# A change to a kernel

A Trainium2 kernel in raw Bass. Each change is traced through the code before it is run; then its result is given, and at the end why.

## The inputs

From the reference program:

~~~python
D_MODEL = 1024
BATCH = 1
SEQ = 256
DEPTH = 2
CHUNK = 64
N_A = DEPTH // 2
N_B = DEPTH - N_A
EPS = 1e-6
POOL_WINDOWS = (2, 4, 8, 16)
N_POOL = len(POOL_WINDOWS)
POOL_GD = D_MODEL // N_POOL
N_HEADS = 8
QK_NOPE = 128
QK_ROPE = 64
V_DIM = 128
Q_RANK = 384
KV_RANK = 256
ROPE_THETA = 10000.0
ATTN_SCALE = 1.0 / math.sqrt(QK_NOPE + QK_ROPE)
Q_BLOCK = 128
N_GROUPS = 4
EXPERTS_PER_GROUP = 8
N_EXPERTS = N_GROUPS * EXPERTS_PER_GROUP
TOP_K = 2
D_EXPERT = 512
ROW_BLOCK = 256
RMS_EPS = 1e-6
D_FF = 2816
DA_HEADS = 4
DA_HEAD_DIM = 64
DA_V_DIM = 2 * DA_HEAD_DIM
DA_WIDTH = DA_HEADS * DA_V_DIM
ML_HEADS = 4
ML_QK_DIM = 64
ML_V_DIM = 128
ML_WIDTH = ML_HEADS * ML_V_DIM
ML_CONV = 4
ML_QK_COLS = 2 * ML_HEADS * ML_QK_DIM
MIX_WIDTH = DA_WIDTH + ML_WIDTH
COLS = (DA_HEADS * 2 * DA_HEAD_DIM, DA_HEADS * 2 * DA_HEAD_DIM, DA_WIDTH,
        ML_QK_COLS, ML_WIDTH, ML_WIDTH, 2 * ML_HEADS)
SPLIT_IDX = tuple(int(s) for s in np.cumsum(COLS)[:-1])
def setup_inputs(seed=0):
    out = dict(first_inputs(seed))
    for name, value in second_inputs(seed + 1).items():
        if name != "x":
            out[name + "_2"] = value
    return out
def setup_inputs(seed=0):
    import zlib
    import numpy as np
    out = dict(_drawn_inputs(seed))
    spreads = {}
    factors = {'kv_norm': 5.195, 'q_norm': 8.0, 'router_group_b': 5.728, 'ml_conv_b_2': 7.256}
    for name, (base, spread) in spreads.items():
        noise = np.random.default_rng([zlib.crc32(name.encode()), seed]).standard_normal(out[name].shape)
        drawn = base * np.exp(spread * noise) if base else spread * noise
        out[name] = __import__('jax').numpy.asarray(drawn.astype(out[name].dtype))
    for name, factor in factors.items():
        out[name] = (out[name] * factor).astype(out[name].dtype)
    return out
~~~

## The kernel

This version passes the check below. Parts that the changes do not touch are left out, as marked.

~~~python
import math
from contextlib import ExitStack
import numpy as np
import concourse.bass as bass
from concourse import mybir
F32 = mybir.dt.float32
F32R = mybir.dt.float32r
U32 = mybir.dt.uint32
ALU = mybir.AluOpType
ACT = mybir.ActivationFunctionType
AX = mybir.AxisListType
EPS = 1e-6
NS = 7
# ... lines 14 to 46 left out
EARLY = 2
STAGES = ["pool", "moe0", "mla", "moe1", "ffn00", "mix0", "ffn01", "ffn10", "mix1", "ffn11"]
# ... lines 49 to 57 stand in the diff
    def up(self):
        self.n += 1
        return self.sem
# ... lines 61 to 96 left out
def ring_of():
    out, at, held, count = {}, 0, {}, [0] * NS
# ... lines 99 to 111 left out
def lam_init(l):
    return 0.8 - 0.6 * math.exp(-0.3 * l)
def end_unit(stage):
    return min([u for u in UNIT.values() if u > UNIT[stage]] + [UNITS])
def build(nc, W):
    with ExitStack() as ctx:
# ... lines 118 to 128 left out
        RING = sb("RING", [128, HOME, SLOT])
        X = sb("X", [128, 2, 1024])
        XS = sb("XS", [128, 2, 1024])
        HT = sb("HT", [128, 8, 256])
        CS = sb("CS", [128, NCST])
# ... lines 134 to 136 left out
        JK = sb("JK", [128, 1024])
# ... lines 138 to 143 left out
        HTH = sb("HTH", [128, 2, 8, 128], F32R, at=place["HT"])
        HTL = sb("HTL", [128, 2, 8, 128], F32R, at=place["XS"])
# ... lines 146 to 150 left out
        PS = ctx.enter_context(nc.psum_tensor("PS", [128, 8, 512], F32))
# ... lines 152 to 161 left out
        s_hi, s_lo, s_unit = sem("s_hi"), sem("s_lo"), sem("s_unit")
# ... lines 163 to 175 left out
        (s_tq, s_sw, s_qr, s_sc, s_pm, s_mx, s_ex, s_pw, s_pt3, s_ptc, s_pv, s_oh, s_ol) = (
            sem(n) for n in ("s_tq", "s_sw", "s_qr", "s_sc", "s_pm", "s_mx", "s_ex", "s_pw", "s_pt3", "s_ptc", "s_pv", "s_oh",
                             "s_ol"))
# ... lines 179 to 186 left out
        RINGS = ring_of()
        def cs(name, p=128):
            o, w = CST[name]
            return CS[0:p, o:o + w]
        def ve(name):
            o, w = VEC[name]
            return VE[:, o:o + w]
# ... lines 194 to 198 left out
        def slab(name):
            return slot_view(RINGS[name][0])
# ... lines 201 to 218 left out
        def al(n, of=None):
            w[0] += n
            assert w[0] <= 13440, w[0]
            return (WK if of is None else of)[:, w[0] - n:w[0]]
        mo.S = al(2048).rearrange("p (b n) -> p b n", b=2)
# ... lines 224 to 255 left out
        ml.TQ = al(512).rearrange("p (k n) -> p k n", k=2)
        ml.R2 = al(256)
        P0 = al(1280)
        ml.P = P0[:, 0:1152].rearrange("p (k n) -> p k n", k=3)
# ... lines 260 to 266 left out
        mx = Area()
        w[0] = 0
        mx.DQ = al(1024).rearrange("p (h n) -> p h n", h=4)
        mx.DK = al(1024).rearrange("p (h n) -> p h n", h=4)
        mx.DV = al(1024).rearrange("p (b n) -> p b n", b=2)
        mx.QK = al(4 * 260).rearrange("p (c n) -> p c n", c=4)
# ... lines 273 to 279 stand in the diff
        mx.UT = al(8).rearrange("p (b h) -> p b h", b=2)
        mx.NT = al(8).rearrange("p (b h) -> p b h", b=2)
        mx.LT = al(8)
        mx.T1 = al(512)
        mx.R2 = al(256)
# ... lines 285 to 291 stand in the diff
            return SPLIT[:, RINGS["unit", u][0], z, 0:a * n].rearrange("p (a n) -> p a n", a=a)
        def unit_pair(u):
            return unit_part(u, 0), unit_part(u, 1)
# ... lines 295 to 303 left out
        def pair(v):
            return v.rearrange("p (b n) -> p b n", b=2)
        def load_slab(sp, name):
            s, _, before = RINGS[name]
# ... lines 308 to 310 left out
            dst = RING[:, s, 2048:2048 + width] if name[0] == "unit" else slot_view(s)[:, 0:width]
# ... lines 312 to 361 left out
        def pool_program(po):
            own = Own(s_p)
            def inverse_rms(out, ss, n, after, times, done):
                q = times ** -2.0
                po.wait_ge(*after)
                po.tensor_scalar(out, ss, q / n, q * EPS, ALU.mult, ALU.add).then_inc(own.up(), 1)
                po.wait_ge(own.sem, own.n)
                po.tensor_tensor(out, out, MH[:, 0:out.shape[1]], ALU.pow).then_inc(done, 1)
# ... lines 370 to 388 left out
            for b in range(2):
                inverse_rms(SM[:, 12 + b:13 + b], SM[:, b:b + 1], 1024, (s_sq, 8 + b + 1), 1.0, s_frs)
# ... lines 391 to 400 stand in the diff
                    if j + 1 < len(SECOND):
                        norm(5 + j, b)
        def three(pe, out, left, right, start, stop):
            (lh, ll), (rh, rl) = left, right
            pe.matmul(out, ll, rh, start=start, stop=False)
            pe.matmul(out, lh, rl, start=False, stop=False)
            return pe.matmul(out, lh, rh, start=False, stop=stop)
# ... lines 408 to 416 left out
            def out(g):
                pe.wait_ge(s_pht, g + 1)
                for b in range(2):
                    o = PS[:, 4 + 2 * b + g // 2, (g % 2) * 256:(g % 2) * 256 + 256]
                    pe.matmul(o, HT[:, 2 * g, b * 128:b * 128 + 128], PW[:, 2 * g, :], start=True, stop=False)
                    pe.matmul(o, HT[:, 2 * g + 1, b * 128:b * 128 + 128], PW[:, 2 * g + 1, :], start=False,
                              stop=True).then_inc(s_po, 1)
# ... lines 424 to 438 left out
        def pe_turn(pe, stage, src, rows_done, then):
            base, ident = turn_base(stage), CS[0:128, 0:128]
# ... lines 441 to 495 left out
            def gate_rows(g):
                pe.wait_ge(s_xe, 16 * l + 2 * g + 2)
                pe.wait_ge(s_G, 4 * l + (2 if g == 0 else 4))
                pe.transpose(PS[:, 3, 0:128], mo.G[:, 0, g * 128:g * 128 + 128], ident)
                pe.transpose(PS[:, 3, 128:256], mo.G[:, 1, g * 128:g * 128 + 128], ident).then_inc(s_grt, 1)
# ... lines 501 to 727 left out
            def rotate(r):
                pe.wait_ge(s_tq, r + 1)
                pe.matmul(PS[:, 6 + r % 2, 256:512], cs("swap"), ml.TQ[:, r % 2, :], start=True,
                          stop=True).then_inc(s_sw, 1)
# ... lines 732 to 845 left out
        def both(c):
            return HTH[:, :, c, :], HTL[:, :, c, :]
# ... lines 848 to 898 left out
        def pe_mix(pe, stage, after):
            l, j = int(stage[3]), SECOND.index(stage)
            u0, ident = UNIT[stage], CS[0:128, 0:128]
            for b in range(2):
                pe_rows(pe, stage, b)
            def gates():
                pe.wait_ge(s_gwl, l + 1)
                for z in range(2):
                    for c in range(8):
                        o = 8 * c + 4 * z
# ... lines 909 to 939 stand in the diff
                for b in range(2):
                    pe.transpose(PS[:, 0, b * 4:b * 4 + 4], mx.U[0:4, b * 128:b * 128 + 128], CS[0:4, 0:4])
                    t = pe.transpose(PS[:, 0, 8 + b * 4:12 + b * 4], mx.NEM[0:4, b * 128:b * 128 + 128], CS[0:4, 0:4])
                t.then_inc(s_gp, 1)
            def decays(h):
                dp, ch = 64 * (h % 2), h // 2
# ... lines 946 to 1096 stand in the diff
            pe_moe(pe, 0)
            pe_mla(pe)
            pe_moe(pe, 1)
            pe_block(pe, "ffn00", 0)
            for j, stage in enumerate(SECOND):
                after = (lambda: pe_block(pe, SECOND[j + 1], 0)) if j + 1 < len(SECOND) else None
# ... lines 1103 to 1106 left out
        def scalar_program(ac):
            junk = [None]
            def square(src, total, done, view=None, scale=1.0):
                if junk[0]:
                    ac.wait_ge(*junk[0])
                n = int(np.prod(src.shape[1:]))
                dst = JK[:, 0:n] if view is None else view
                ac.activation(dst, src, ACT.Square, scale=scale, accum_out=total).then_inc(done[0], 1)
                junk[0] = done
            def hi(u):
                ac.wait_ge(*landed(("unit", u)))
                ac.activation(unit_part(u, 0), loaded(u), ACT.Copy).then_inc(s_hi, 1)
# ... lines 1119 to 1132 left out
            def halves(stage, b):
                base, gain = turn_base(stage) + 4 * b, ve(f"ng{stage[3]}{dict(ffn0=0, mix=2, ffn1=4)[stage[0:3] + stage[4:]]}")
                for c in range(8):
                    if c % 2 == 0:
                        ac.wait_ge(s_tp, base + c // 2 + 1)
                    ac.activation(HTH[:, b, c, :], PS[:, 4 + c // 2, (c % 2) * 128:(c % 2) * 128 + 128], ACT.Copy,
                                  scale=gain[:, c:c + 1]).then_inc(s_hth, 1)
# ... lines 1140 to 1322 left out
                def scores(h):
                    p = ml.P[:, h % 3, :]
                    m, s = SM[:, 32 + 2 * (h % 3):34 + 2 * (h % 3)], SM[:, 40 + 2 * (h % 3):42 + 2 * (h % 3)]
                    ac.wait_ge(s_mx, 2 * h + 2)
                    for i, (a, z) in enumerate(((0, 128), (128, 384))):
                        ac.activation(p[:, a:z], p[:, a:z], ACT.Exp, bias=m[:, i:i + 1],
                                      accum_out=s[:, i:i + 1]).then_inc(s_ex, 1)
# ... lines 1330 to 1359 left out
            def ffn(stage):
# ... lines 1361 to 1373 left out
                def gated(f):
# ... lines 1375 to 1380 left out
                    ac.activation(HFH[:, f, :], ff.VV[:, f % 2, :], ACT.Copy).then_inc(s_hfh, 1)
# ... lines 1382 to 1392 left out
            def mix(stage):
# ... lines 1394 to 1406 stand in the diff
                        p, q = mx.P[:, h % 2, d, :], 4 * (h % 2) + 2 * d
# ... lines 1408 to 1411 left out
                def probs(h):
                    q = 4 * (h % 2)
                    s = SM[:, 40 + q:44 + q]
                    ac.wait_ge(s_mrc, 4 * l + h + 1)
                    for i, (a, z) in enumerate(((0, 128), (128, 384))):
                        ac.activation(mx.P[:, h % 2, 1, a:z], mx.P[:, h % 2, 1, a:z], ACT.Copy,
                                      scale=s[:, 2 + i:3 + i]).then_inc(s_mp1, 1)
                def weights(h):
# ... lines 1420 to 1438 stand in the diff
                def sums(h):
                    ac.wait_ge(s_ym, 4 * l + h + 1)
                    for b in range(2):
                        square(mx.YM[:, b, h * 128:h * 128 + 128], mx.SSM[:, 2 * h + b:2 * h + b + 1],
                               (s_nsq, 8 * l + 2 * h + b + 1))
                ac.activation(GWH[:, :], ve(f"gw{l}"), ACT.Copy).then_inc(s_gwh, 1)
                for b in range(2):
                    ac.wait_ge(*((s_unit, u0 + 2) if b else (s_r0, 2 * j + 1)))
                    ac.activation(mx.DV[:, b, :], PS[:, 2 * b, :], ACT.Copy).then_inc(s_dv, 1)
                    hi(u0 + 5 + 2 * b)
                    ac.wait_ge(*((s_unit, u0 + 4) if b else (s_r0, 2 * j + 2)))
                    ac.activation(mx.MV[:, b, :, 0:128], PS[:, 2 * b + 1, :].rearrange("p (h n) -> p h n", h=4),
                                  ACT.Copy).then_inc(s_mvc, 1)
                    if b == 0:
                        hi(u0 + 6)
                ac.wait_ge(s_gv, 6 * l + 1)
                ac.activation(mx.LT[:, 2:4], mx.LT[:, 0:2], ACT.Exp).then_inc(s_gx, 1)
                ac.wait_ge(s_gv, 6 * l + 4)
# ... lines 1457 to 1519 stand in the diff
            mla()
# ... lines 1521 to 1532 left out
        def vector_program(dv):
# ... lines 1534 to 1536 left out
            def lo(u):
                dv.wait_ge(s_hi, u + 1)
                dv.tensor_tensor(unit_part(u, 1), loaded(u), unit_part(u, 0).bitcast(F32), ALU.subtract).then_inc(s_lo, 1)
# ... lines 1540 to 1542 left out
            def halves(stage, b):
                gain = ve(f"ng{stage[3]}{dict(ffn0=0, mix=2, ffn1=4)[stage[0:3] + stage[4:]]}")
                at = 16 * SECOND.index(stage) + 8 * b
# ... lines 1546 to 1871 left out
                    dv.scalar_tensor_tensor(p, PS[:, h % 2, 0:384], ATT, cs("mask"), ALU.mult, ALU.add).then_inc(s_pm, 1)
# ... lines 1873 to 1940 left out
            def mix(stage):
                l, u0, gb = int(stage[3]), UNIT[stage], ve(f"gb{stage[3]}")
                cos, sin, r4 = cs("cos"), cs("sin"), slice(0, 4)
                dv.memset(mx.QK[:, :, 0:3], 0.0).then_inc(own.up(), 1)
# ... lines 1945 to 1957 stand in the diff
                    for d in range(2):
                        p, q = mx.P[:, h % 2, d, :], 4 * (h % 2) + 2 * d
# ... lines 1960 to 1966 stand in the diff
                            dv.tensor_reduce(SM[:, 32 + q + i:33 + q + i], p[:, a:z], AX.X, ALU.max,
                                             negate=True).then_inc(s_mx, 1)
                def probs(h):
# ... lines 1970 to 1975 left out
                    for i, (a, z) in enumerate(((0, 128), (128, 384))):
# ... lines 1977 to 1998 stand in the diff
                    if h >= 2:
# ... lines 2000 to 2004 left out
                def decayed(h):
                    e = mx.E[h % 2]
                    dv.wait_ge(s_mxe, 4 * l + h + 1)
                    dv.wait_ge(s_mqk, 4 * l + h + 1)
                    dv.scalar_tensor_tensor(e, PS[:, 1, 0:384], 0.125, e, ALU.mult, ALU.mult).then_inc(s_mem, 1)
                    dv.wait_ge(s_mem, 4 * l + h + 1)
                    for a in (0, 256):
                        dv.tensor_tensor(e[:, a:a + 128], e[:, a:a + 128], cs("caus"), ALU.mult).then_inc(s_mce, 1)
                def sums(h):
# ... lines 2014 to 2022 left out
                    dv.reciprocal(dn, dn).then_inc(own.up(), 1)
# ... lines 2024 to 2033 stand in the diff
                lv = mx.LR.rearrange("p (a k n) -> p a k n", a=2, k=2)
# ... lines 2035 to 2037 left out
                dv.tensor_reduce(mx.LT[:, 0:2], lv[:, :, 0, :], AX.X, ALU.add).then_inc(s_gv, 1)
# ... lines 2039 to 2042 left out
                dv.tensor_scalar(mx.GI[r4, :], PS[0:4, 4, 0:256], gb[r4, 0:1], None, ALU.add).then_inc(s_gv, 1)
                dv.tensor_scalar(mx.GF[r4, :], PS[0:4, 4, 256:512], gb[r4, 1:2], None, ALU.add).then_inc(s_gv, 1)
                dv.wait_ge(s_gv, 6 * l + 3)
# ... lines 2046 to 2048 left out
                dv.scalar_tensor_tensor(mx.GF[r4, :], mx.GF[r4, :], 0.0, mx.T5[r4, :], ALU.min,
                                        ALU.subtract).then_inc(own.up(), 1)
                dv.tensor_tensor(mx.LT[:, 4:5], mx.LT[:, 2:3], mx.LT[:, 3:4], ALU.subtract).then_inc(own.up(), 1)
# ... lines 2052 to 2054 left out
                dv.tensor_scalar(mx.LT[:, 4:5], mx.LT[:, 4:5], lam_init(l), None, ALU.add).then_inc(own.up(), 1)
                settle()
                dv.tensor_tensor(mx.U[r4, :], mx.GI[r4, :], mx.FC[r4, :], ALU.subtract).then_inc(own.up(), 1)
                settle()
                dv.tensor_tensor_scan(mx.MM[r4, :], mx.U[r4, :], mx.U[r4, :], 0.0, ALU.max,
                                      ALU.bypass).then_inc(own.up(), 1)
                settle()
# ... lines 2062 to 2120 stand in the diff
            moe(1)
# ... lines 2122 to 2134 left out
        def _(sp):
            sync_program(sp)
        @block.tensor
        def _(pe):
            tensor_program(pe)
        @block.vector
        def _(dv):
            vector_program(dv)
        @block.scalar
        def _(ac):
            scalar_program(ac)
        @block.gpsimd
        def _(po):
# ... lines 2148 to 2164 left out
    co, si = np.cos(ang), np.sin(ang)
# ... lines 2166 to 2174 left out
    for g, win in enumerate((2, 4, 8, 16)):
# ... lines 2176 to 2214 left out
def in_slabs(a):
    def slab(w):
        n = w.ndim
        w = w.reshape(*w.shape[:-2], w.shape[-2] // 128, 128, w.shape[-1])
        w = w.transpose(*range(n - 2), n - 1, n - 2, n)
        return np.ascontiguousarray(w.reshape(*w.shape[:-2], -1))
    return {"pool_w": slab(a["pool_w"][0].reshape(1024, 256)), "w_gate": slab(a["w_gate"]), "w_up": slab(a["w_up"]),
            "w_down": slab(a["w_down"]), "units": in_units(a, slab)}
def in_units(a, slab):
# ... lines 2224 to 2227 left out
    parts = [slab(a["w_dkv"][:, 0:256]), np.concatenate([key, key], 2), slab(down[0:512]), slab(down[512:1024]),
# ... lines 2229 to 2232 left out
    for stage in SECOND:
        l = int(stage[3])
        if stage[:3] == "ffn":
            win, wout = a["ffn_w_in_2"][l, int(stage[4])], a["ffn_w_out_2"][l, int(stage[4])]
            parts += [slab(win[512 * s:512 * s + 512, o:o + 512]) for o in (0, 2816) for s in range(2)]
            for f in range(512, 2816, 256):
                parts += [slab(win[:, f:f + 256]), slab(win[:, 2816 + f:3072 + f])]
            parts += [slab(wout[256 * s:256 * s + 256]) for s in range(11)]
# ... lines 2241 to 2249 stand in the diff
        units[u, :, 0:w.shape[1]] = w
# ... lines 2251 to 2271 left out
~~~

## The check

Each version is built for the chip and then run in the instruction-level simulator with its race detector on. The run must end, and the outputs must be finite and agree with the reference within bounds. A version can fail by a data race, a semaphore race, a deadlock, NaN or inf, wrong values, a read of memory that it has not written, or a refusal by the build. The simulator fills memory that was never written with NaN and refuses most reads of bytes that still belong to an earlier tile.

## Change 1, to the kernel above

~~~diff
--- before.py
+++ after.py
@@ -49,9 +49,7 @@
 SECOND = ["ffn00", "mix0", "ffn01", "ffn10", "mix1", "ffn11"]
 UNIT = {"mla": 0, "ffn00": 14, "mix0": 47, "ffn01": 63, "ffn10": 96, "mix1": 129, "ffn11": 145}
 UNITS = 178
-HEAD_BANK = [5, 6, 7, 4]
-HEADS = [("q", 0), ("q", 1), ("k", 0), ("k", 1), ("q", 2), ("q", 3), ("k", 2), ("k", 3)]
-KEY_AT = [2, 3, 6, 7]
+HEAD_BANK = [5, 4]
 class Own:
     def __init__(self, sem):
         self.sem, self.n = sem, 0
@@ -273,7 +271,9 @@
         mx.CO = al(1024).rearrange("p (c n) -> p c n", c=4)
         mx.MV = al(8 * 129).rearrange("p (b h n) -> p b h n", b=2, h=4)
         mx.SO = al(1024).rearrange("p (b n) -> p b n", b=2)
-        mx.GI, mx.GF, mx.FC, mx.U, mx.MM, mx.NEM, mx.T5 = (al(256) for _ in range(7))
+        mx.G4 = al(1024)
+        mx.GI, mx.GF, mx.FC, mx.U = (mx.G4[:, 256 * z:256 * z + 256] for z in range(4))
+        mx.MM, mx.NEM, mx.T5 = (al(256) for _ in range(3))
         mx.P = al(4 * 384).rearrange("p (k c n) -> p k c n", k=2, c=2)
         mx.AT = al(768).rearrange("p (k n) -> p k n", k=2)
         mx.LR = SM[:, 256:512]
@@ -285,7 +285,7 @@
         mx.TQ = mx.T1.rearrange("p (k n) -> p k n", k=2)
         mx.YD = al(1024).rearrange("p (b n) -> p b n", b=2)
         mx.YM = mx.QK.rearrange("p c n -> p (c n)")[:, 0:1024].rearrange("p (b n) -> p b n", b=2)
-        mx.E = [mx.P[:, 0, 0, :], mx.P[:, 1, 0, :]]
+        mx.E = [mx.G4[:, 0:384], mx.G4[:, 512:896]]
         mx.SSD, mx.RSD, mx.SSM, mx.RSM = (SM[:, 80 + 8 * z:88 + 8 * z] for z in range(4))
         def unit_part(u, z):
             a, n = SHAPES[u]
@@ -391,10 +391,12 @@
             for j, stage in enumerate(SECOND):
                 if stage[:3] == "mix":
                     l = int(stage[3])
+                    for z in range(2):
+                        inverse_rms(mx.RSD[:, 4 * z:4 * z + 4], mx.SSD[:, 4 * z:4 * z + 4], 128, (s_ysq, 8 * l + 4 * z + 4),
+                                    1.0 - lam_init(l), s_yrs)
                     for h in range(4):
                         inverse_rms(mx.RSM[:, 2 * h:2 * h + 2], mx.SSM[:, 2 * h:2 * h + 2], 128,
                                     (s_nsq, 8 * l + 2 * h + 2), 1.0, s_nrs)
-                    inverse_rms(mx.RSD, mx.SSD, 128, (s_ysq, 8 * l + 8), 1.0 - lam_init(l), s_yrs)
                 for b in range(2):
                     inverse_rms(SM[:, 6 + b:7 + b], SM[:, 4 + b:5 + b], 1024, (s_psq, 2 * j + b + 1),
                                 post_place(stage)[2], s_prs)
@@ -909,31 +911,35 @@
                         t = three(pe, pair(PS[0:4, 4, z * 256:z * 256 + 256]), (GWH[:, o:o + 4], GWL[:, o:o + 4]), both(c),
                                   c == 0, c == 7)
                 t.then_inc(s_gp, 1)
-            def column(h):
-                u = u0 + 4 + h // 2
-                hi, lo = unit_pair(u)
-                o = 128 * (h % 2)
-                pe.wait_ge(s_lo, u + 1)
-                if h == 3:
-                    pe.wait_ge(s_gv, 6 * l + 3)
-                for c in range(8):
-                    t = three(pe, pair(PS[:, HEAD_BANK[h], 0:256]), (hi[:, c, o:o + 128], lo[:, c, o:o + 128]), both(c),
-                              c == 0, c == 7)
-                t.then_inc(s_unit if h % 2 else s_mc, 1)
             def head(i):
-                u = u0 + 6 + i // 2
+                u = u0 + 4 + i // 2
                 hi, lo = unit_pair(u)
                 o = 128 * (i % 2)
                 pe.wait_ge(s_lo, u + 1)
-                pe.wait_ge(*((s_qkc, 4 * l + i + 1) if i < 4 else (s_qr, 4 + 8 * l + i - 3)))
+                if i == 1:
+                    pe.wait_ge(s_gv, 6 * l + 3)
+                elif i >= 2:
+                    pe.wait_ge(s_qr, 4 + 8 * l + i - 1)
                 for c in range(8):
-                    t = three(pe, pair(PS[:, HEAD_BANK[i % 4], 0:256]), (hi[:, c, o:o + 128], lo[:, c, o:o + 128]), both(c),
+                    t = three(pe, pair(PS[:, HEAD_BANK[i % 2], 0:256]), (hi[:, c, o:o + 128], lo[:, c, o:o + 128]), both(c),
                               c == 0, c == 7)
                 t.then_inc(s_unit if i % 2 else s_mq, 1)
             def rotate(i):
                 pe.wait_ge(s_tq, 4 + 8 * l + i + 1)
-                pe.matmul(PS[:, HEAD_BANK[i % 4], 256:512], cs("swap"), mx.TQ[:, i % 2, :], start=True,
+                pe.matmul(PS[:, HEAD_BANK[i % 2], 256:512], cs("swap"), mx.TQ[:, i % 2, :], start=True,
                           stop=True).then_inc(s_sw, 1)
+            def column(i):
+                u = u0 + 8 + i // 2
+                hi, lo = unit_pair(u)
+                o = 128 * (i % 2)
+                pe.wait_ge(s_lo, u + 1)
+                if i == 0:
+                    pe.wait_ge(s_unc, 2 * l + 2)
+                    pe.wait_ge(s_dv, 2 * l + 2)
+                    pe.wait_ge(s_mvc, 2 * l + 2)
+                for c in range(8):
+                    t = three(pe, pair(PS[:, i, 0:256]), (hi[:, c, o:o + 128], lo[:, c, o:o + 128]), both(c), c == 0, c == 7)
+                t.then_inc(s_unit if i % 2 else s_mc, 1)
             def to_tokens():
                 pe.wait_ge(s_gx, 4 * l + 4)
                 pe.wait_ge(s_dv, 2 * l + 1)
@@ -946,151 +952,153 @@
                 if h:
                     pe.wait_ge(s_mmin, 8 * l + 2 * h)
                 else:
-                    pe.wait_ge(s_unc, 2 * l + 2)
                     pe.wait_ge(s_gv, 6 * l + 6)
+                    pe.wait_ge(s_qkc, 4 * l + 4)
                 pe.matmul(PS[:, 0, 0:256], cs("sel")[0:4, h * 128:h * 128 + 128], mx.MM[0:4, :], start=True, stop=True)
                 pe.matmul(PS[:, 0, 256:384], cs("sel")[0:4, h * 128:h * 128 + 128], mx.MM[0:4, 128:256], start=True,
                           stop=True).then_inc(s_mdm, 1)
                 if h:
                     pe.wait_ge(s_mem, 4 * l + h)
                 else:
-                    pe.wait_ge(s_mvc, 2 * l + 1)
                     pe.wait_ge(s_cos, 4 * l + 4)
-                pe.matmul(PS[:, 1, 0:256], mx.CO[dp:dp + 64, 2 + ch, 0:128], mx.CO[dp:dp + 64, ch, :], start=True, stop=True)
-                pe.matmul(PS[:, 1, 256:384], mx.CO[dp:dp + 64, 2 + ch, 128:256], mx.CO[dp:dp + 64, ch, 128:256], start=True,
-                          stop=True).then_inc(s_mqk, 1)
+                k, q = mx.CO[dp:dp + 64, 2 * ch + 1, :], mx.CO[dp:dp + 64, 2 * ch, :]
+                pe.matmul(PS[:, 1, 0:256], k[:, 0:128], q, start=True, stop=True)
+                pe.matmul(PS[:, 1, 256:384], k[:, 128:256], q[:, 128:256], start=True, stop=True).then_inc(s_mqk, 1)
             def sums(h):
                 e, bo = mx.E[h % 2], 2 + h % 2
                 pe.wait_ge(s_mce, 8 * l + 2 * h + 2)
                 if h >= 2:
                     pe.wait_ge(s_ym, 4 * l + h - 1)
                 else:
-                    pe.wait_ge(s_dv, 2 * l + 2)
-                    pe.wait_ge(s_mvc, 2 * l + 2)
                     pe.wait_ge(s_mv1, l + 1)
                 pe.matmul(PS[:, bo, 0:129], e[:, 0:128], mx.MV[:, 0, h, :], start=True, stop=True)
                 pe.matmul(PS[:, bo, 129:258], e[:, 128:256], mx.MV[:, 0, h, :], start=True, stop=False)
                 pe.matmul(PS[:, bo, 129:258], e[:, 256:384], mx.MV[:, 1, h, :], start=False, stop=True).then_inc(s_ms, 1)
             def scores(h):
-                pe.wait_ge(s_qr, 4 + 8 * l + max(KEY_AT[h] + 1, 6))
+                pe.wait_ge(s_qr, 4 + 8 * l + 2 * h + 2)
                 for d in range(2):
                     if h:
                         pe.wait_ge(s_pm, 8 + 8 * l + 2 * (h - 1) + d + 1)
+                    if h >= 2:
+                        pe.wait_ge(*((s_yd0, 4 * l + h - 1) if d else (s_ptc, 8 + 4 * l + h - 1)))
                     for i in range(2):
-                        o = PS[:, 5 + d, 0:128] if i == 0 else PS[:, 5 + d, 128:384]
+                        o = PS[:, 6 + d, 0:128] if i == 0 else PS[:, 6 + d, 128:384]
                         t = pe.matmul(o, mx.DQ[64 * d:64 * d + 64, h, i * 128:i * 128 + 128],
                                       mx.DK[64 * d:64 * d + 64, h, 0:128 + 128 * i], start=True, stop=True)
                     t.then_inc(s_sc, 1)
             def weights(h):
                 pe.wait_ge(s_mw, 8 * l + 2 * h + 2)
-                if h:
-                    pe.wait_ge(s_ptc, 8 + 4 * l + h)
-                else:
-                    pe.wait_ge(s_qr, 4 + 8 * l + 7)
+                if h < 3:
+                    pe.wait_ge(s_pm, 8 + 8 * l + 2 * h + 3)
                 for i in range(3):
-                    t = pe.transpose(PS[:, 7, i * 128:i * 128 + 128], mx.P[:, h % 2, 0, i * 128:i * 128 + 128], ident)
+                    t = pe.transpose(PS[:, 6, i * 128:i * 128 + 128], mx.P[:, h % 2, 0, i * 128:i * 128 + 128], ident)
                 t.then_inc(s_pt3, 1)
             def outs(h):
                 a = mx.AT[:, h % 2, :]
                 pe.wait_ge(s_ptc, 8 + 4 * l + h + 1)
-                if h == 0:
-                    pe.wait_ge(s_qr, 4 + 8 * l + 8)
-                else:
-                    pe.wait_ge(s_yd0, 4 * l + h)
+                if h < 3:
+                    pe.wait_ge(s_pm, 8 + 8 * l + 2 * h + 4)
                 v0, v1 = mx.DV[:, 0, h * 128:h * 128 + 128], mx.DV[:, 1, h * 128:h * 128 + 128]
-                pe.matmul(PS[:, 4, 0:128], a[:, 0:128], v0, start=True, stop=True)
-                pe.matmul(PS[:, 4, 128:256], a[:, 128:256], v0, start=True, stop=False)
-                pe.matmul(PS[:, 4, 128:256], a[:, 256:384], v1, start=False, stop=True).then_inc(s_pv, 1)
-            def last_rows(u, b):
+                pe.matmul(PS[:, 7, 0:128], a[:, 0:128], v0, start=True, stop=True)
+                pe.matmul(PS[:, 7, 128:256], a[:, 128:256], v0, start=True, stop=False)
+                pe.matmul(PS[:, 7, 128:256], a[:, 256:384], v1, start=False, stop=True).then_inc(s_pv, 1)
+            def gate_rows(k, b):
+                u = u0 + 10 + k
                 hi, lo = unit_pair(u)
                 pe.wait_ge(s_lo, u + 1)
-                if u == u0 + 10:
-                    pe.wait_ge(s_ym, 4 * l + 3 + b)
+                if k == 0:
+                    pe.wait_ge(s_qr, 4 + 8 * l + 8)
                 for cc in range(4):
-                    c = 4 * (u - u0 - 10) + cc
-                    t = three(pe, PS[:, 2 + b, :], (HTH[:, b, c, :], HTL[:, b, c, :]), (hi[:, cc, :], lo[:, cc, :]),
+                    c = 4 * k + cc
+                    t = three(pe, PS[:, 4 + b, :], (HTH[:, b, c, :], HTL[:, b, c, :]), (hi[:, cc, :], lo[:, cc, :]),
                               c == 0, c == 7)
                 if b:
                     t.then_inc(s_unit, 1)
-            def turn_heads(src, bank):
+            def turn_attention(z):
+                pe.wait_ge(s_ydn, 2 * l + z + 1)
+                pe.wait_ge(*((s_yd0, 4 * l + 4) if z else (s_ptc, 8 + 4 * l + 4)))
+                for i in range(2):
+                    for b in range(2):
+                        t = pe.transpose(PS[:, 6 + z, i * 256 + b * 128:i * 256 + b * 128 + 128],
+                                         mx.YD[:, b, (2 * z + i) * 128:(2 * z + i) * 128 + 128], ident)
+                t.then_inc(s_yt, 1)
+            def turn_recurrence(b):
+                pe.wait_ge(s_ymn, 8 * l + 4 * b + 4)
+                pe.wait_ge(s_ol, 8 + 12 * l + 2 * b + 2)
                 for i in range(4):
-                    for b in range(2):
-                        t = pe.transpose(PS[:, bank + i // 2, (i % 2) * 256 + b * 128:(i % 2) * 256 + b * 128 + 128],
-                                         src[:, b, i * 128:i * 128 + 128], ident)
-                    if i % 2:
-                        t.then_inc(s_yt, 1)
+                    t = pe.transpose(PS[:, 6 + b, i * 128:i * 128 + 128], mx.YM[:, b, i * 128:i * 128 + 128], ident)
+                t.then_inc(s_yt, 1)
             def out(k, b, done=None, before=None):
                 hi, lo = unit_pair(u0 + 12 + k)
                 pe.wait_ge(s_lo, u0 + 13 + k)
+                if k == 0:
+                    pe.wait_ge(*((s_ym, 4 * l + 4) if b else (s_mem, 4 * l + 4)))
                 for c in range(2):
-                    f = (4, 6, 0, 2)[k] + c
-                    pe.wait_ge(s_ol, 8 + 8 * l + (4 if k < 2 else 2 * k + c + 1))
+                    f = 2 * k + c
+                    pe.wait_ge(s_ol, 8 + 12 * l + f + 1 + (4 * b if f >= 4 else 0))
                     if c and before:
                         before()
                     for h in range(2):
                         t = three(pe, PS[:, 2 * b + h, :], (HTH[:, b, f, :], HTL[:, b, f, :]),
-                                  (hi[:, c, h * 512:h * 512 + 512], lo[:, c, h * 512:h * 512 + 512]), f == 4, f == 3)
+                                  (hi[:, c, h * 512:h * 512 + 512], lo[:, c, h * 512:h * 512 + 512]), f == 0, f == 7)
                 if done:
                     t.then_inc(done, 1)
             gates()
-            for h in range(4):
-                column(h)
             head(0)
             head(1)
             rotate(0)
-            to_tokens()
             head(2)
             rotate(1)
+            to_tokens()
             head(3)
+            scores(0)
             rotate(2)
-            decays(0)
             head(4)
             rotate(3)
+            scores(1)
+            head(5)
+            weights(0)
+            rotate(4)
+            head(6)
+            outs(0)
+            rotate(5)
+            scores(2)
+            head(7)
+            weights(1)
+            rotate(6)
+            column(0)
+            outs(1)
+            rotate(7)
+            scores(3)
+            column(1)
+            weights(2)
+            column(2)
+            outs(2)
+            column(3)
+            weights(3)
+            gate_rows(0, 0)
+            outs(3)
+            decays(0)
+            gate_rows(1, 0)
             decays(1)
             sums(0)
-            head(5)
-            rotate(4)
+            turn_attention(0)
+            gate_rows(0, 1)
             decays(2)
             sums(1)
-            head(6)
-            rotate(5)
+            turn_attention(1)
             decays(3)
+            gate_rows(1, 1)
             sums(2)
-            head(7)
-            rotate(6)
-            scores(0)
             sums(3)
-            last_rows(u0 + 10, 0)
-            rotate(7)
-            scores(1)
-            last_rows(u0 + 10, 1)
-            weights(0)
-            last_rows(u0 + 11, 0)
-            scores(2)
-            last_rows(u0 + 11, 1)
-            weights(1)
-            outs(0)
-            scores(3)
-            weights(2)
-            pe.wait_ge(s_ymn, 8 * l + 8)
-            pe.wait_ge(s_mem, 4 * l + 4)
-            turn_heads(mx.YM, 0)
-            outs(1)
             out(0, 0)
-            weights(3)
-            outs(2)
             out(1, 0)
-            outs(3)
-            pe.wait_ge(s_so, 2 * l + 2)
-            out(0, 1, s_unit)
-            pe.wait_ge(s_ydn, l + 1)
-            pe.wait_ge(s_pm, 8 + 8 * l + 8)
-            turn_heads(mx.YD, 5)
+            turn_recurrence(0)
             out(2, 0)
             out(3, 0, s_half)
-            out(1, 1, s_unit)
-            out(2, 1, s_unit)
-            out(3, 1, s_unit, after)
+            turn_recurrence(1)
+            for k in range(4):
+                out(k, 1, s_unit, after if k == 3 else None)
         def tensor_program(pe):
             pe.wait_ge(s_cs, 16)
             pe_pool(pe)
@@ -1394,13 +1402,13 @@
                 l, j = int(stage[3]), SECOND.index(stage)
                 u0 = UNIT[stage]
                 def head(i):
-                    ac.wait_ge(*((s_unit, u0 + 7 + i // 2) if i % 2 else (s_mq, 4 * l + i // 2 + 1)))
+                    ac.wait_ge(*((s_unit, u0 + 5 + i // 2) if i % 2 else (s_mq, 4 * l + i // 2 + 1)))
                     if i >= 2:
                         ac.wait_ge(s_qr, 4 + 8 * l + i - 1)
-                    ac.activation(mx.TQ[:, i % 2, :], PS[:, HEAD_BANK[i % 4], 0:256], ACT.Copy).then_inc(s_tq, 1)
-                def column(h):
-                    ac.wait_ge(*((s_unit, u0 + 5 + h // 2) if h % 2 else (s_mc, 2 * l + h // 2 + 1)))
-                    ac.activation(mx.QK[:, h, 3:259], PS[:, HEAD_BANK[h], 0:256], ACT.Copy).then_inc(s_qkc, 1)
+                    ac.activation(mx.TQ[:, i % 2, :], PS[:, HEAD_BANK[i % 2], 0:256], ACT.Copy).then_inc(s_tq, 1)
+                def column(i):
+                    ac.wait_ge(*((s_unit, u0 + 9 + i // 2) if i % 2 else (s_mc, 2 * l + i // 2 + 1)))
+                    ac.activation(mx.QK[:, i, 3:259], PS[:, i, 0:256], ACT.Copy).then_inc(s_qkc, 1)
                 def scores(h):
                     ac.wait_ge(s_mx, 16 + 16 * l + 4 * h + 4)
                     for d in range(2):
@@ -1420,19 +1428,25 @@
                     ac.wait_ge(s_pt3, 8 + 4 * l + h + 1)
                     if h >= 2:
                         ac.wait_ge(s_pv, 8 + 4 * l + h - 1)
-                    ac.activation(mx.AT[:, h % 2, :], PS[:, 7, 0:384], ACT.Copy).then_inc(s_ptc, 1)
+                    ac.activation(mx.AT[:, h % 2, :], PS[:, 6, 0:384], ACT.Copy).then_inc(s_ptc, 1)
                 def outs(h):
                     ac.wait_ge(s_pv, 8 + 4 * l + h + 1)
-                    ac.activation(mx.YD[:, :, h * 128:h * 128 + 128], pair(PS[:, 4, 0:256]), ACT.Copy).then_inc(s_yd0, 1)
+                    ac.activation(mx.YD[:, :, h * 128:h * 128 + 128], pair(PS[:, 7, 0:256]), ACT.Copy).then_inc(s_yd0, 1)
                     ac.wait_ge(s_yd0, 4 * l + h + 1)
                     for b in range(2):
-                        square(mx.YD[:, b, h * 128:h * 128 + 128], mx.SSD[:, 4 * b + h:4 * b + h + 1],
+                        square(mx.YD[:, b, h * 128:h * 128 + 128], mx.SSD[:, 2 * h + b:2 * h + b + 1],
                                (s_ysq, 8 * l + 2 * h + b + 1))
-                def turned(c, bank):
-                    if c % 2 == 0:
-                        ac.wait_ge(s_yt, 4 * l + {4: 1, 6: 2, 0: 3, 2: 4}[c])
-                    ac.activation(HTH[:, :, c, :], pair(PS[:, bank, (c % 2) * 256:(c % 2) * 256 + 256]), ACT.Copy,
-                                  scale=ve(f"yg{l}")[:, c:c + 1]).then_inc(s_oh, 1)
+                def attention_turned(z):
+                    ac.wait_ge(s_yt, 4 * l + z + 1)
+                    for i in range(2):
+                        c = 2 * z + i
+                        ac.activation(HTH[:, :, c, :], pair(PS[:, 6 + z, i * 256:i * 256 + 256]), ACT.Copy,
+                                      scale=ve(f"yg{l}")[:, c:c + 1]).then_inc(s_oh, 1)
+                def recurrence_turned(b):
+                    ac.wait_ge(s_yt, 4 * l + 3 + b)
+                    for i in range(4):
+                        ac.activation(HTH[:, b, 4 + i, :], PS[:, 6 + b, i * 128:i * 128 + 128], ACT.Copy,
+                                      scale=ve(f"yg{l}")[:, 4 + i:5 + i]).then_inc(s_oh, 1)
                 def decays(h):
                     ac.wait_ge(s_mmin, 8 * l + 2 * h + 2)
                     ac.activation(mx.E[h % 2], mx.E[h % 2], ACT.Exp).then_inc(s_mxe, 1)
@@ -1457,63 +1471,63 @@
                 ac.activation(mx.T5[0:4, :], mx.FC[0:4, :], ACT.Exp, scale=-1.0).then_inc(s_gx, 1)
                 ac.wait_ge(s_gx, 4 * l + 2)
                 ac.activation(mx.T5[0:4, :], mx.T5[0:4, :], ACT.Ln, bias=1.0).then_inc(s_gx, 1)
-                column(0)
-                column(1)
+                head(0)
+                head(1)
                 ac.wait_ge(s_gv, 6 * l + 5)
                 ac.activation(mx.NEM[0:4, :], mx.NEM[0:4, :], ACT.Exp, scale=-1.0).then_inc(s_gx, 1)
                 hi(u0 + 8)
-                column(2)
-                column(3)
+                head(2)
                 hi(u0 + 9)
-                head(0)
-                head(1)
-                ac.wait_ge(s_cov, 16 * l + 16)
-                for h in range(4):
-                    ac.activation(mx.CO[:, h, :], mx.CO[:, h, :], ACT.Silu).then_inc(s_cos, 1)
-                head(2)
+                head(3)
+                scores(0)
+                head(4)
+                probs(0)
                 hi(u0 + 10)
-                head(3)
-                decays(0)
-                head(4)
-                hi(u0 + 11)
-                decays(1)
-                sums(0)
                 head(5)
-                decays(2)
-                sums(1)
-                head(6)
-                hi(u0 + 12)
-                decays(3)
-                sums(2)
-                head(7)
-                scores(0)
-                sums(3)
-                probs(0)
-                hi(u0 + 13)
                 scores(1)
                 weights(0)
+                head(6)
                 probs(1)
+                outs(0)
+                head(7)
                 scores(2)
+                weights(1)
+                probs(2)
+                column(0)
+                outs(1)
+                hi(u0 + 11)
+                scores(3)
+                column(1)
+                weights(2)
+                column(2)
+                probs(3)
+                outs(2)
+                column(3)
+                weights(3)
+                outs(3)
+                ac.wait_ge(s_cov, 16 * l + 16)
+                for i in range(4):
+                    ac.activation(mx.CO[:, i, :], mx.CO[:, i, :], ACT.Silu).then_inc(s_cos, 1)
+                hi(u0 + 12)
+                decays(0)
+                hi(u0 + 13)
+                decays(1)
+                attention_turned(0)
+                sums(0)
+                decays(2)
+                attention_turned(1)
+                sums(1)
+                decays(3)
+                hi(u0 + 14)
+                sums(2)
+                sums(3)
                 ac.wait_ge(s_unit, u0 + 12)
                 for b in range(2):
-                    ac.activation(mx.SO[:, b, :], PS[:, 2 + b, :], ACT.Sigmoid).then_inc(s_so, 1)
-                weights(1)
-                outs(0)
-                probs(2)
-                scores(3)
-                weights(2)
-                for c in range(4, 8):
-                    turned(c, c // 2 - 2)
-                hi(u0 + 14)
-                probs(3)
-                outs(1)
-                weights(3)
+                    ac.activation(mx.SO[:, b, :], PS[:, 4 + b, :], ACT.Sigmoid).then_inc(s_so, 1)
                 hi(u0 + 15)
                 next_rows(SECOND[j + 1])
-                outs(2)
-                outs(3)
-                for c in range(4):
-                    turned(c, 5 + c // 2)
+                recurrence_turned(0)
+                recurrence_turned(1)
             for b in range(2):
                 norm(0, b)
             moe(0)
@@ -1945,13 +1959,13 @@
                 dv.memset(mx.MV[:, :, :, 128:129], 1.0).then_inc(s_mv1, 1)
                 dv.wait_ge(s_gwh, l + 1)
                 dv.tensor_tensor(GWL[:, :], ve(f"gw{l}"), GWH[:, :].bitcast(F32), ALU.subtract).then_inc(s_gwl, 1)
-                def rotate(q):
-                    dst = (mx.DQ if HEADS[q][0] == "q" else mx.DK)[:, HEADS[q][1], :]
-                    dv.wait_ge(s_tq, 4 + 8 * l + q + 1)
-                    dv.tensor_tensor(dst, mx.TQ[:, q % 2, :], cos, ALU.mult).then_inc(own.up(), 1)
-                    dv.wait_ge(s_sw, 4 + 8 * l + q + 1)
-                    dv.wait_ge(s_qr, 4 + 8 * l + q)
-                    dv.tensor_tensor(mx.R2, PS[:, HEAD_BANK[q % 4], 256:512], sin, ALU.mult).then_inc(own.up(), 1)
+                def rotate(i):
+                    dst = (mx.DK if i % 2 else mx.DQ)[:, i // 2, :]
+                    dv.wait_ge(s_tq, 4 + 8 * l + i + 1)
+                    dv.tensor_tensor(dst, mx.TQ[:, i % 2, :], cos, ALU.mult).then_inc(own.up(), 1)
+                    dv.wait_ge(s_sw, 4 + 8 * l + i + 1)
+                    dv.wait_ge(s_qr, 4 + 8 * l + i)
+                    dv.tensor_tensor(mx.R2, PS[:, HEAD_BANK[i % 2], 256:512], sin, ALU.mult).then_inc(own.up(), 1)
                     settle()
                     dv.tensor_tensor(dst, dst, mx.R2, ALU.add).then_inc(s_qr, 1)
                 def scores(h):
@@ -1960,7 +1974,7 @@
                         dv.wait_ge(s_sc, 16 + 8 * l + 2 * h + d + 1)
                         if h >= 2:
                             dv.wait_ge(s_pt3, 8 + 4 * l + h - 1)
-                        dv.scalar_tensor_tensor(p, PS[:, 5 + d, 0:384], 0.125, cs("mask"), ALU.mult,
+                        dv.scalar_tensor_tensor(p, PS[:, 6 + d, 0:384], 0.125, cs("mask"), ALU.mult,
                                                 ALU.add).then_inc(s_pm, 1)
                         dv.wait_ge(s_pm, 8 + 8 * l + 2 * h + d + 1)
                         for i, (a, z) in enumerate(((0, 128), (128, 384))):
@@ -1977,22 +1991,38 @@
                         dv.wait_ge(s_mp1, 8 * l + 2 * h + i + 1)
                         dv.scalar_tensor_tensor(mx.P[:, h % 2, 0, a:z], mx.P[:, h % 2, 0, a:z], s[:, i:i + 1],
                                                 mx.P[:, h % 2, 1, a:z], ALU.mult, ALU.subtract).then_inc(s_mw, 1)
-                def conv(h):
+                def attention_normed(z):
+                    yd = mx.YD.rearrange("p b (h n) -> p h b n", h=4)[:, 2 * z:2 * z + 2, :, :]
+                    rs = mx.RSD[:, 4 * z:4 * z + 4].rearrange("p (h b) -> p h b", h=2)
+                    dv.wait_ge(s_yrs, 2 * l + z + 1)
+                    for i in range(2):
+                        t = dv.tensor_tensor(yd[:, i, :, :], yd[:, i, :, :], rs[:, i, :].unsqueeze(2).to_broadcast([128, 2, 128]),
+                                             ALU.mult)
+                        if i:
+                            t.then_inc(s_ydn, 1)
+                def conv(i):
                     cw, cb = ve(f"cw{l}"), ve(f"cb{l}")
-                    co, at = mx.CO[:, h, :], 16 * l + 4 * h
-                    dv.wait_ge(s_qkc, 4 * l + h + 1)
-                    dv.tensor_scalar(co, mx.QK[:, h, 0:256], cw[:, h:h + 1], cb[:, h:h + 1], ALU.mult,
+                    co, at, h = mx.CO[:, i, :], 16 * l + 4 * i, 2 * (i % 2) + i // 2
+                    dv.wait_ge(s_qkc, 4 * l + i + 1)
+                    dv.tensor_scalar(co, mx.QK[:, i, 0:256], cw[:, h:h + 1], cb[:, h:h + 1], ALU.mult,
                                      ALU.add).then_inc(s_cov, 1)
                     for j in range(1, 4):
                         dv.wait_ge(s_cov, at + j)
-                        dv.scalar_tensor_tensor(co, mx.QK[:, h, j:j + 256], cw[:, 4 * j + h:4 * j + h + 1], co, ALU.mult,
+                        dv.scalar_tensor_tensor(co, mx.QK[:, i, j:j + 256], cw[:, 4 * j + h:4 * j + h + 1], co, ALU.mult,
                                                 ALU.add).then_inc(s_cov, 1)
-                def turned(c, bank):
-                    at = (c | 1) - 4 if c >= 4 else (c | 1) + 4
-                    dv.wait_ge(s_oh, 8 + 8 * l + at + 1)
-                    dv.scalar_tensor_tensor(HTL[:, :, c, :], pair(PS[:, bank, (c % 2) * 256:(c % 2) * 256 + 256]),
-                                            ve(f"yg{l}")[:, c:c + 1], HTH[:, :, c, :].bitcast(F32), ALU.mult,
-                                            ALU.subtract).then_inc(s_ol, 1)
+                def attention_turned(z):
+                    dv.wait_ge(s_oh, 8 + 12 * l + 2 * z + 2)
+                    for i in range(2):
+                        c = 2 * z + i
+                        dv.scalar_tensor_tensor(HTL[:, :, c, :], pair(PS[:, 6 + z, i * 256:i * 256 + 256]),
+                                                ve(f"yg{l}")[:, c:c + 1], HTH[:, :, c, :].bitcast(F32), ALU.mult,
+                                                ALU.subtract).then_inc(s_ol, 1)
+                def recurrence_turned(b):
+                    dv.wait_ge(s_oh, 8 + 12 * l + 4 * b + 8)
+                    for i in range(4):
+                        dv.scalar_tensor_tensor(HTL[:, b, 4 + i, :], PS[:, 6 + b, i * 128:i * 128 + 128],
+                                                ve(f"yg{l}")[:, 4 + i:5 + i], HTH[:, b, 4 + i, :].bitcast(F32), ALU.mult,
+                                                ALU.subtract).then_inc(s_ol, 1)
                 def decays(h):
                     e = mx.E[h % 2]
                     dv.wait_ge(s_mdm, 4 * l + h + 1)
@@ -2024,10 +2054,10 @@
                     settle()
                     dv.tensor_tensor(mx.YM[:, :, h * 128:h * 128 + 128], o[:, :, 0:128],
                                      dn.unsqueeze(2).to_broadcast([128, 2, 128]), ALU.mult).then_inc(s_ym, 1)
-                def close(h):
-                    dv.wait_ge(s_nrs, 4 * l + h + 1)
-                    dv.wait_ge(s_so, 2 * l + 2)
-                    for b in range(2):
+                def close(b):
+                    dv.wait_ge(s_nrs, 4 * l + 4)
+                    dv.wait_ge(s_so, 2 * l + b + 1)
+                    for h in range(4):
                         y = mx.YM[:, b, h * 128:h * 128 + 128]
                         dv.scalar_tensor_tensor(y, y, mx.RSM[:, 2 * h + b:2 * h + b + 1], mx.SO[:, b, h * 128:h * 128 + 128],
                                                 ALU.mult, ALU.mult).then_inc(s_ymn, 1)
@@ -2062,59 +2092,58 @@
                 dv.tensor_tensor(mx.NEM[r4, :], mx.FC[r4, :], mx.MM[r4, :], ALU.add).then_inc(s_gv, 1)
                 dv.wait_ge(s_gv, 6 * l + 5)
                 dv.tensor_scalar(mx.MM[r4, :], mx.MM[r4, :], -1.0, None, ALU.mult).then_inc(s_gv, 1)
-                conv(0)
-                conv(1)
+                rotate(0)
                 lo(u0 + 8)
-                conv(2)
-                conv(3)
-                lo(u0 + 9)
-                rotate(0)
+                rotate(1)
                 dv.wait_ge(s_gp, 2 * l + 2)
                 dv.tensor_copy(mx.UT, PS[:, 0, 0:8].rearrange("p (b h) -> p b h", b=2)).then_inc(s_unc, 1)
                 dv.tensor_copy(mx.NT, PS[:, 0, 8:16].rearrange("p (b h) -> p b h", b=2)).then_inc(s_unc, 1)
                 dv.wait_ge(s_unc, 2 * l + 2)
-                rotate(1)
+                lo(u0 + 9)
+                scores(0)
+                rotate(2)
+                rotate(3)
+                probs(0)
+                scores(1)
                 lo(u0 + 10)
-                rotate(2)
+                rotate(4)
+                rotate(5)
+                probs(1)
+                scores(2)
+                rotate(6)
+                probs(2)
+                rotate(7)
+                scores(3)
+                lo(u0 + 11)
+                conv(0)
+                attention_normed(0)
+                conv(1)
+                probs(3)
+                conv(2)
+                conv(3)
+                lo(u0 + 12)
                 decays(0)
+                attention_normed(1)
                 decayed(0)
-                rotate(3)
-                lo(u0 + 11)
+                lo(u0 + 13)
                 decays(1)
                 decayed(1)
                 sums(0)
-                rotate(4)
+                attention_turned(0)
                 decays(2)
                 decayed(2)
                 sums(1)
-                rotate(5)
-                lo(u0 + 12)
+                attention_turned(1)
                 decays(3)
                 decayed(3)
+                lo(u0 + 14)
                 sums(2)
-                rotate(6)
-                scores(0)
                 sums(3)
-                rotate(7)
-                probs(0)
-                lo(u0 + 13)
-                scores(1)
-                probs(1)
-                scores(2)
-                for h in range(4):
-                    close(h)
-                probs(2)
-                scores(3)
-                for c in range(4, 8):
-                    turned(c, c // 2 - 2)
-                lo(u0 + 14)
-                probs(3)
+                close(0)
+                recurrence_turned(0)
+                close(1)
                 lo(u0 + 15)
-                dv.wait_ge(s_yrs, l + 1)
-                yd = mx.YD.rearrange("p b (h n) -> p (b h) n", h=4)
-                dv.tensor_tensor(yd, yd, mx.RSD.unsqueeze(2).to_broadcast([128, 8, 128]), ALU.mult).then_inc(s_ydn, 1)
-                for c in range(4):
-                    turned(c, 5 + c // 2)
+                recurrence_turned(1)
             pool()
             moe(0)
             mla()
@@ -2241,9 +2270,10 @@
         else:
             win, wout = a["mix_w_in_2"][l], a["mix_w_out_2"][l]
             parts += [slab(win[512 * s:512 * s + 512, o:o + 512]) for o in (1024, 2048) for s in range(2)]
-            parts += [slab(win[:, o:o + 256]) for o in (1536, 1792, 0, 512, 256, 768)]
+            parts += [slab(np.concatenate([win[:, o:o + 128], win[:, o + m:o + m + 128]], 1))
+                      for o, m in ((0, 512), (128, 512), (256, 512), (384, 512), (1536, 256), (1664, 256))]
             parts += [slab(win[512 * s:512 * s + 512, 2560:3072]) for s in range(2)]
-            parts += [slab(wout[256 * s:256 * s + 256]) for s in (2, 3, 0, 1)]
+            parts += [slab(wout[256 * s:256 * s + 256]) for s in range(4)]
     units = np.zeros((UNITS, 128, 2048), np.float32)
     for u, w in enumerate(parts):
         w = w.reshape(128, -1)
~~~

### Trace

1. Hunks in order.
 - Constants: `HEAD_BANK = [5, 4]`; `HEADS` and `KEY_AT` are gone.
 - Buffers: `mx.G4` (1024 columns) now holds GI, GF, FC and U. `mx.E` moves from `mx.P` to `G4[0:384]` and `G4[512:896]`.
 - Pool: RSD is computed in two halves before RSM (`s_ysq`, `s_yrs`).
 - PE: heads use banks 5 and 4, and columns use banks 0 to 3. Attention uses banks 6 and 7, and output-gate rows use 4 and 5. Turned outputs use 6 and 7. A new issue order follows.
 - ACT: `attention_turned`, `recurrence_turned`, new indices and a new order (`s_yt`, `s_oh`).
 - DVE: `attention_normed`, permuted `conv`, turned halves, `close(b)` and a new order (`s_ydn`, `s_ol`).
 - Host: unit columns are repacked.

2. Space: seven areas of 256 become 1024 plus three of 256, so the total is unchanged. Does E destroy live gate data? `decays` is the first writer of E, after `dv.wait_ge(s_gp, 2 * l + 2)` has closed the transposes of U and NEM. FC and GI are consumed by DVE and ACT before `s_gv` 6l+5 and 6l+6. MM and NEM lie outside G4. This closes.

3. Host packing: pair (0,512) gives q0,k0 and (384,512) gives q3,k3. This matches `(mx.DK if i % 2 else mx.DQ)[:, i // 2, :]`. Columns (1536,256) and (1664,256) give chunks 0,2,1,3 for i=0..3, and `2 * (i % 2) + i // 2` gives 0,2,1,3. `decays` takes q from `2 * ch` and k from `2 * ch + 1`. The values agree.

4. Pool statistics: `SSD[:, 2 * h + b]` puts heads 0,1 in columns 0:4, complete at `s_ysq` 8l+4, and heads 2,3 complete at 8l+8. `s_yrs` rises by two a layer and is waited for at 2l+z+1. The broadcast of `rs[:, i, :]` has shape [128,2,128], equal to the YD slice.

5. Banks 4 and 5: `head(1)` writes bank 4, which held the gates, and waits `s_gv` 6l+3, after GI and GF were read. `head(2)` into bank 5 waits `s_qr` for rotation 0. `gate_rows(0, 0)` waits `s_qr` 4+8l+8, so both head banks are free.

6. Banks 6 and 7: `weights(0)` waits `s_pm` 8+8l+3, which is scores(1), d=0. `scores(2)` d=0 waits `s_ptc` 8+4l+1 and d=1 waits `s_yd0` 4l+1. `weights(3)` has no bank wait of its own, but PE passed `outs(2)`, which waits `s_ptc` 8+4l+3. `outs(3)` waits `s_ptc` 8+4l+4, which ACT posts after its `outs(2)` copy. `turn_attention` waits for the last copy of each bank. No bank conflict remains here.

7. Banks 0 to 3: `column(0)` waits `s_unc`, `s_dv` and `s_mvc` at 2l+2. `decays(0)` waits `s_qkc` 4l+4, and sums follow it. `out(0, 0)` waits `s_mem` 4l+4 and `out(0, 1)` waits `s_ym` 4l+4. Closed.

8. Deadlock walk, l=0. DVE `scores(0)` needs PE `scores(0)`, which needs rotations 0 and 1. PE `rotate(3)` follows `head(4)`, which needs rotation 2. ACT `probs(0)` follows `head(4)`. Middle: DVE `rotate(5)` needs PE `outs(0)`, which needs ACT `weights(0)`, reached after scores(1). PE `scores(2)` needs `s_yd0` 1, from ACT `outs(0)` after `probs(1)`, and DVE `probs(1)` precedes its own `scores(2)`. Late: `conv(3)` needs ACT `column(3)` after `probs(3)` and `outs(2)`, and DVE has done `probs(3)` by then. No cycle appears.

9. Unit counts: rows leave `s_unit` at u0+4, heads raise it to u0+8, columns to u0+10, `gate_rows(·, 1)` to u0+12 and outs to u0+16. ACT waits u0+5+i//2, u0+9+i//2 and u0+12. They agree.

10. Output counts: a layer posts four attention halves and eight recurrence halves, hence 12l. `out` waits 8+12l+f+1, plus 4b for f≥4: f=7, b=1 gives 12. `turn_recurrence(b)` waits for 2 or 4 halves, which free banks 6 and 7.

11. HTH and HTL carry two kinds of content: first the normalized rows read by `both(c)` and `gate_rows`, later the turned outputs. Are all readers of the old content finished before the turned writes? PE issues, after `sums(0)`:
 `turn_attention(0)`, then `gate_rows(0, 1)`.
 The former ends in `t.then_inc(s_yt, 1)`. The latter, with k=0, b=1, reads `(HTH[:, b, c, :], HTL[:, b, c, :])` for c=0,1,2,3.

12. ACT `attention_turned(0)` waits only `ac.wait_ge(s_yt, 4 * l + z + 1)`, value 1 at l=0. It then writes `HTH[:, :, c, :]` for c=0 and 1. The middle `:` covers b=1, so the bytes are HTH[:,1,0:2,:], exactly what `gate_rows(0, 1)` still has to read. The wait is met by the transposes before `gate_rows(0, 1)`; nothing waits for its matmuls.

13. Could an earlier ACT wait cover them? ACT's preceding work is `decays(1)` on `s_mmin` 8l+4, whose producer depends on PE `decays(1)`, also before `turn_attention(0)`. The first post after the reads is `gate_rows(0, 1)`'s own `s_unit` to u0+11, and ACT waits for u0+12 only before the Sigmoid. DVE `attention_turned(0)` waits `s_oh` 8+12l+2, an ACT post, then writes HTL[:,:,0:2,:], also unordered with those reads. PE's in-order issue orders only PE, and the Trainium skill says engines synchronize only through semaphores.

14. The neighbours: `turn_attention(1)` stands after `gate_rows(0, 1)`, so c=2,3 are safe. `gate_rows(1, 1)` reads c=4..7, which the recurrence writes only after `turn_recurrence`, issued later. The b=0 gate rows both precede `turn_attention(0)`. The hole is c=0,1 of row block 1, in both layers.

15. Weighing: allocation, packing, banks, counts and queue order all close. The unordered write of HTH against the read by `gate_rows(0, 1)` exists on every run of mix0, and HTL has the same fault one step later. If ACT lands first, the gate values would also be wrong, but the race detector should report the conflicting accesses before any comparison. The forecast is a data race on HTH.

Verdict before the run: it fails with a data race (chance of passing: 4 in 100).

### Result

The version failed with a data race.

~~~text
RaceCondition: Single-core race (core 0)
WRITE(HTH_64) without proper synchronization with prior op READ(HTH_64) which is PE instruction #7447, but this WRITE is only synchronized with PE instructions through #7444.
Prior Instruction I-15703 :  PE Matmult out=[dt.float32@PS_set+2560:[[4096, 128], [1, 512]]] in=[dt.float32r@SPLIT_63_set+16384:[[24576, 128], [1, 512]], dt.float32r@HTH_64_set+1024:[[2048, 128], [1, 128]]] start_tensor_calc=False stop_tensor_calc=False tile_size=(128, 128) tile_position=(0, 0) 
Current Instruction I-26343 : ACT Activation wait:S[s_yt]>=1 out=[dt.float32r@HTH_64_set:[[2048, 128], [1024, 2], [1, 128]]] in=[dt.float32@PS_set+3072:[[4096, 128], [1, 256]], 0, dt.float32@VE_54_set+93:[[857, 128], [1, 1]], 0] func=ActivationFunctionType.Copy  update:S[s_oh]++1
~~~

## Trying a fix

Steps 11 to 13 found this fault. The prior op, PE #7447, reads `HTH_64` at +1024, the b=1 half, in `gate_rows(0, 1)`. The current op is ACT's write in `attention_turned(0)`, whose `s_yt`>=1 covers PE only through #7444. The matmuls must precede that post.

~~~diff
--- before.py
+++ after.py
@@ -1083,6 +1083,6 @@
             decays(1)
             sums(0)
+            gate_rows(0, 1)
             turn_attention(0)
-            gate_rows(0, 1)
             decays(2)
             sums(1)
~~~

The post of `s_yt` now follows every read of c=0..3, so ACT's write is ordered, and DVE's write of HTL through `s_oh`. `gate_rows(0, 1)` repeats waits that `gate_rows(0, 0)` already passed, so the swap adds no blocking. The order of `s_unit` posts stays, and `gate_rows(1, 1)` still precedes `turn_recurrence(0)`. The main risk is a second fault hidden behind the first, perhaps in the left-out lines. Chance of passing: 85 in 100.

The patched version passed the check.

The run confirms that posting `s_yt` after `gate_rows(0, 1)` orders the writes behind its reads, and that no second fault shows in the simulator; the patched version was not run on a chip. The patch cures the fault by issue order and adds no wait. These gate-row matmuls can no longer run beside ACT's first attention writes; on c=0 and 1 that overlap was the fault itself. The rest of the change stays. Two sentences of the try are too wide. The matmuls did not have to precede that post: a wait of ACT for `s_unit` u0+11 before its writes would order them too (not run). And `out` still reads c=0..3 after the post, but there it reads the new content.

## Why change 1 failed

The rule comes from the Trainium skill's overview page: engines synchronize only through semaphores. A post therefore releases a writer only from the reads that complete before it. The TensorE page states that matmuls complete in program order, so reads issued ahead of the posting transpose are covered.

Before the change, all four `last_rows` blocks stood ahead of both `turn_heads` calls, so every post of `s_yt` followed every gate read.

A chip could be harmed too: by the same rule ACT may overwrite normalized rows that a gate matmul still reads (not run).

The trace in hindsight. The verdict before the run was right. Steps 11 to 13 decided it, by asking which readers of the old HTH rows come after the `s_yt` post. Step 12 overstates: "exactly what `gate_rows(0, 1)` still has to read" is wrong, because that block reads c=0..3 and the write covers c=0,1. Its "nothing waits for its matmuls" is too wide; step 13 names ACT's later wait for u0+12. The HTL hazard in step 15 is gone in the patched version, since DVE's `s_oh` wait follows ACT's ordered writes. The patched version's pass supports, in the simulator, the closed doubts on banks, deadlock and counts. Step 2 leans partly on left-out lines for the gate data.

To carry over. When a reordering lets a buffer be reused for new content, list the readers of the old content, on any engine, that are not ordered before the increment that releases the writer, and check that each of them is ordered before the write: for example by issuing it, if it is a compute instruction and the increment sits on a compute instruction or a drain, ahead of that increment on the engine that posts it, through another wait, or, for a compute reader on the writer's own engine, through an explicit drain.
